# A change to a kernel

A Trainium2 kernel in raw Bass. Each change is traced through the code before it is run; then its result is given, and at the end why.

## The inputs

From the reference program:

~~~python
D_MODEL = 2048
BATCH = 1
SEQ = 256
DEPTH = 2
N_MEM = 256
EPS = 1e-6
N_EVEN = (DEPTH + 1) // 2
N_ODD = DEPTH // 2
SB_HEADS = 4
SB_HEAD_DIM = 256
SB_WIDTH = SB_HEADS * SB_HEAD_DIM
SB_BLOCK = 128
SB_MASK_VALUE = -1e4
POOL_WINDOWS = (2, 4, 8, 16)
POOL_GROUPS = len(POOL_WINDOWS)
POOL_WIDTH = D_MODEL - SB_WIDTH
POOL_GROUP_DIM = POOL_WIDTH // POOL_GROUPS
EVEN_IN = 3 * SB_WIDTH + POOL_WIDTH
GLA_HEADS = 4
GLA_KEY_DIM = D_MODEL // 2
GLA_VAL_DIM = D_MODEL
GLA_HK = GLA_KEY_DIM // GLA_HEADS
GLA_HV = GLA_VAL_DIM // GLA_HEADS
GLA_GATE_RANK = 16
GLA_GATE_NORMALIZER = 16.0
GLA_CHUNK = 64
ODD_IN = 2 * GLA_KEY_DIM + 2 * GLA_VAL_DIM + GLA_GATE_RANK
X_HEADS = 4
X_HEAD_DIM = D_MODEL // X_HEADS
D_FF = -(-8 * D_MODEL // (3 * 256)) * 256
kernel_name = "stickbreak_pool_gla_hybrid_trunk"
F32 = jnp.float32
_drawn_inputs = setup_inputs
def setup_inputs(seed: int = 0) -> dict:
    key = jax.random.key(seed)
    ks = jax.random.split(key, 20)
    def nrm(k, shape, fan_in):
        return jax.random.normal(k, shape, F32) * (fan_in ** -0.5)
    D = D_MODEL
    return {
        "x": jax.random.normal(ks[0], (BATCH, SEQ, D), F32),
        "mem": jax.random.normal(ks[1], (BATCH, N_MEM, D), F32),
        "norms": 1.0 + 0.1 * jax.random.normal(ks[2], (DEPTH, 6, D), F32),
        "mem_norm": 1.0 + 0.1 * jax.random.normal(ks[3], (D,), F32),
        "even_w_in": nrm(ks[4], (N_EVEN, D, EVEN_IN), D),
        "pool_w": nrm(ks[5], (N_EVEN, POOL_GROUPS, POOL_GROUP_DIM, POOL_GROUP_DIM), POOL_GROUP_DIM),
        "pool_scale": 1.0 + 0.1 * jax.random.normal(ks[6], (N_EVEN, POOL_WIDTH), F32),
        "even_w_out": nrm(ks[7], (N_EVEN, D, D), D),
        "odd_w_in": nrm(ks[8], (N_ODD, D, ODD_IN), D),
        "gla_gate_w": nrm(ks[9], (N_ODD, GLA_GATE_RANK, GLA_KEY_DIM), GLA_GATE_RANK),
        "gla_gate_b": 0.1 * jax.random.normal(ks[10], (N_ODD, GLA_KEY_DIM), F32),
        "gla_gnorm": 1.0 + 0.1 * jax.random.normal(ks[11], (N_ODD, GLA_HV), F32),
        "odd_w_out": nrm(ks[12], (N_ODD, GLA_VAL_DIM, D), GLA_VAL_DIM),
        "xattn_wq": nrm(ks[13], (DEPTH, D, D), D),
        "xattn_wk": nrm(ks[14], (DEPTH, D, D), D),
        "xattn_wv": nrm(ks[15], (DEPTH, D, D), D),
        "xattn_wo": nrm(ks[16], (DEPTH, D, D), D),
        "ffn_w_gate": nrm(ks[17], (DEPTH, D, D_FF), D),
        "ffn_w_up": nrm(ks[18], (DEPTH, D, D_FF), D),
        "ffn_w_down": nrm(ks[19], (DEPTH, D_FF, D), D_FF),
    }
def setup_inputs(seed=0):
    import zlib
    import numpy as np
    out = dict(_drawn_inputs(seed))
    spreads = {}
    factors = {}
    for name, (base, spread) in spreads.items():
        noise = np.random.default_rng([zlib.crc32(name.encode()), seed]).standard_normal(out[name].shape)
        drawn = base * np.exp(spread * noise) if base else spread * noise
        out[name] = __import__('jax').numpy.asarray(drawn.astype(out[name].dtype))
    for name, factor in factors.items():
        out[name] = (out[name] * factor).astype(out[name].dtype)
    return out
~~~

## The kernel

This version passes the check below. Parts that the changes do not touch are left out, as marked.

~~~python
from collections import namedtuple
from contextlib import ExitStack
import concourse.bass as bass
from concourse import mybir
F32 = mybir.dt.float32
F32R = mybir.dt.float32r
ALU = mybir.AluOpType
ACT = mybir.ActivationFunctionType
AX_X = mybir.AxisListType.X
P = 128
NB = 512
EPS = 1e-6
MASKED = -1e4
CHUNK = 2048
W_SLOTS = 4
HALF = CHUNK // 2
WIDE = 5
WORK = 4
SUMMED = 11
B11, B12, B22, B21 = 0, 1, 2, 3
Strip = namedtuple("Strip", "c n g a u")
def build(nc, x, mem, norms, mem_norm, even_w_in, pool_w, pool_scale, even_w_out, odd_w_in, gate_w,
          gate_b, gnorm, odd_w_out, wq, wk, wv, wo, w_gate, w_up, w_down, out):
    T, D = x.shape
    MT = T // P
    KT = D // P
    FF = w_gate.shape[2]
    FT = FF // P
    LAYERS = norms.shape[0]
# ... lines 30 to 34 left out
    XH, XD = 4, D // 4
    assert (T, D, MT, KT, LAYERS) == (256, 2048, 2, 16, 2) and FF % NB == 0
    plan = {}
# ... lines 38 to 43 left out
        before = 4 * g - sum(1 for k in loaded_sums if k < g)
# ... lines 45 to 137 left out
    def set_count(l, i, s):
        return SET_ROUNDS * l + 1 + SETS * i + SET_ORDER.index(s) + 1
# ... lines 140 to 146 stand in the diff
        return 16 * (RELOADS.index(name) + 1)
    def turn_counts(name, i):
        pl, k = (plan["gla_qk_end"], 0) if name == "gla_qk" and i else (plan[name], i)
        return pl["r"] + k, pl["rf"] + k
    def roots_until(pre):
        return 2 if pre == "mem_norm" else 4 + 4 * (TURNS.index(pre) + 1)
    def strip_of(name, i=0):
        return plan[name]["strips"][i]
    def sums_used(name, i):
        return strip_of(name, i).c + 6 + W_SLOTS
    def cut(w, s):
        return w.rearrange("(s k p) n -> s p k n", s=4, p=P)[s]
    with ExitStack() as ctx:
        cursor = [(nc.sbuf_base + 31) // 32 * 32]
        def place(name, shape, dt, offset):
            return nc.alloc_sbuf_tensor_at(name, [P] + shape, dt, offset=offset)
# ... lines 163 to 169 left out
        def sem(name):
            return ctx.enter_context(nc.semaphore(name))
        KB = 1024
        wide = [sb(f"wide{k}", [CHUNK]) for k in range(WIDE)]
        w_hi = sb("w_hi", [W_SLOTS, CHUNK], F32R)
        w_sum = place("w_sum", [W_SLOTS, CHUNK], F32, cursor[0])
# ... lines 176 to 182 stand in the diff
        area = cursor[0]
        cursor[0] += 56 * KB
# ... lines 185 to 201 left out
        xg = place("xg", [MT, D], F32, area + 16 * KB)
# ... lines 203 to 211 stand in the diff
        sp_t = place("sp_t", [SBH, 384], F32, area + 38 * KB)
# ... lines 213 to 252 left out
        part = sb("part", [MT])
# ... lines 254 to 269 left out
        ps = ctx.enter_context(nc.psum_tensor("ps", [P, 8, NB], F32))
        kv_dram = nc.dram_tensor("kv_scratch", (LAYERS, 2, P, KT * T), F32, kind="Internal").ap()
        x_dram = nc.dram_tensor("x_scratch", (P, MT * D), F32, kind="Internal").ap()
# ... lines 273 to 282 left out
        x_kept = sem("x_kept")
        x_back = sem("x_back")
        hi_done = sem("hi_done")
        lo_done = sem("lo_done")
        w_used = sem("w_used")
        m0_done = sem("m0_done")
        bank_free = [sem(f"bank_free{i}") for i in range(8)]
        work_full = [None] * WORK + [sem(f"work_full{i}") for i in range(WORK, 8)]
# ... lines 291 to 294 left out
        pv_done = sem("pv_done")
# ... lines 296 to 302 stand in the diff
        pw_in = sem("pw_in")
# ... lines 304 to 360 left out
        hi_ev_at, n_ev = {}, 0
        for name, banks in ([("mem_norm", 8), ("pre_mix0", 8), ("sb_pv", 4), ("pool_map", 8), ("pre_x0", 8),
                             ("x_pv0", 8), ("pre_ff0", 8), ("pre_mix1", 8), ("gla_t", 8), ("pre_x1", 8),
                             ("x_pv1", 8), ("pre_ff1", 8)]):
# ... lines 365 to 419 left out
                    strips("gla_qk", odd_w_in)
                    strips("gla_v", odd_w_in, 2 * GH * GK)
                    strips("gla_r", odd_w_in, 2 * GH * GK + GH * GV)
                    strips("mix_out1", odd_w_out)
# ... lines 424 to 441 left out
        def _(pool):
# ... lines 443 to 467 left out
            def spill_x(xs):
                for m in range(MT):
                    pool.wait_ge(x_done, xs - 1 + m)
                    pool.dma_start(x_dram[:, m * D:(m + 1) * D], xres[:, m, :]).then_inc(x_kept, 16)
            def reload_x(kept, used):
                pool.wait_ge(x_kept, kept_count(kept))
                pool.wait_ge(w_used, used)
                pool.dma_start(xres[:].rearrange("p m n -> p (m n)"), x_dram).then_inc(x_back, 16)
# ... lines 476 to 487 left out
            load_gain(norms[0, 0])
# ... lines 489 to 496 stand in the diff
            for t in range((2 << 3) - 1):
# ... lines 498 to 522 left out
            for l in range(LAYERS):
                if l == 0:
                    load_pre_gain(norms[0, 2])
                    pool.wait_ge(w_used, sums_used("sb_vu", 1))
                    pool.dma_start(xres[:], x.rearrange("(m p) n -> p m n", p=P)).then_inc(x_again, 16)
                    pool.wait_ge(bank_free[7], plan["pool_map"]["r"] + 2)
                    load_gain(norms[0, 1])
                else:
# ... lines 531 to 535 left out
                    for t, q0 in ((0, 0), (1, P)):
                        part = gla_sc[:, :, t, q0:T]
# ... lines 538 to 543 left out
                    pool.wait_ge(gnorm_used, 1)
                    load_gain(norms[1, 1])
# ... lines 546 to 553 stand in the diff
                else:
                    pool.wait_ge(w_used, sums_used("mix_out0", 1))
# ... lines 556 to 565 stand in the diff
                reload_x(f"x_out{l}", sums_used(f"x_out{l}", 1))
                turn_roots()
                spill_x(2 * (3 * l + 2))
                for st in plan[f"gu{l}"]["strips"][1:]:
# ... lines 570 to 579 left out
                pool.wait_ge(w_used, strip_of(f"down{l}", 1).c + B_CHUNK + 6 + W_SLOTS)
# ... lines 581 to 596 left out
        def _(act):
# ... lines 598 to 608 left out
            def split_halves(st, s, halves=range(2)):
# ... lines 610 to 616 left out
                for h in halves:
                    if c == 0 and h:
                        landed(0)
                    part = slice(h * HALF, (h + 1) * HALF)
                    nc.scalar.activation(w_hi[:, c % W_SLOTS, part], src[:, part], ACT.Copy).then_inc(hi_done, 1)
            nothing = lambda: None
# ... lines 623 to 707 left out
            def round_transposes(name, m, chunks=(0,) * 4):
                pl = plan[name]
                for b in range(4):
                    if chunks[b]:
                        act.wait_ge(w_used, chunks[b] + W_SLOTS)
                    act.wait_ge(work_full[WORK + b], pl["rf"] + m + 1)
                    nc.scalar.activation(
                        act_hi[:, 4 * b:4 * b + 4, m * P:(m + 1) * P],
                        ps[:, WORK + b, :].rearrange("p (k t) -> p k t", t=P), ACT.Copy).then_inc(hi_ev, 1)
            def take_m0(st, q, dst, scale=None):
                def run():
                    act.wait_ge(m0_done, st.a + q + 1)
                    nc.scalar.activation(dst, ps[:, 2 * q, :], ACT.Copy, scale=by_token(scale, 0))\
                        .then_inc(bank_free[2 * q], 1)
                return run
            def take_both(st, q, reuse=(), scale=None):
                def run():
                    for m in range(MT):
                        if m == 0:
                            act.wait_ge(m0_done, st.a + q + 1)
                            for free in reuse:
                                act.wait_ge(*free)
                        else:
                            act.wait_ge(w_used, st.c + 4 * q + 4 + W_SLOTS)
                        nc.scalar.activation(nat[:, q, m, :], ps[:, 2 * q + m, :], ACT.Copy,
                                             scale=by_token(scale, m))\
# ... lines 734 to 740 stand in the diff
                        act.wait_ge(rstd_done, roots_until(pre))
                for i, st in enumerate(pl["strips"]):
# ... lines 743 to 748 stand in the diff
                                .then_inc(bank_free[b], 1)
                        return run
                    def reuse(q, i=i):
                        return ((work_full[WORK + 2 * q + 1], pl["rf"] + i),) if pl["rf"] + i else ()
# ... lines 753 to 811 left out
            def output(name, st_next, nxt):
                st, st1 = plan[name]["strips"]
                rest8(st)
                left_squares = lambda: (square_banks([(0, 0)], 0), square_banks([(1, 0)], 1))
                def take_right():
                    for m in range(MT):
                        if m == 0:
                            act.wait_ge(m0_done, st.a + 2)
                        else:
                            act.wait_ge(w_used, st.c + 8 + W_SLOTS)
                        cols, bank = slice(NB, 2 * NB), ps[:, 2 + m, :]
                        nc.scalar.activation(y[:, m, cols], bank, ACT.Copy)
                        nc.scalar.activation(hx[:, m, cols], bank, ACT.Square, accum_out=ssq_part[:, m, 1:2])                            .then_inc(bank_free[2 + m], 1)
                if st1.g is None:
                    lead(st1, left_squares, lambda: (square_banks([(2, 1)], 0), square_banks([(3, 1)], 1)))
                    rest8(st1, before_7=lambda: (square_banks([(0, 2)], 0), square_banks([(1, 2)], 1)))
                else:
                    lead(st1, left_squares, take_right, lambda: token_hi(name))
                    rest11(st1, y[:, 0, 3 * NB:], y[:, 1, 3 * NB:])
                return turn(st_next, last_quad(st1), nxt, st1.g is not None)
# ... lines 832 to 866 left out
            def x_square(m):
                def run():
                    act.wait_ge(x_in, 16)
                    square_x(m, y, hx)
                return run
            for l in range(LAYERS):
                if l:
                    act.wait_ge(kv_out[2 * l - 2], 16)
                mv = plan[f"mv{l}"]["strips"]
                if l == 0:
                    take_k = transposed("mk0", kx, mv[0], before_9=x_square(0),
                                        at_end=x_square(1), scale=rst_mem, pre="mem_norm")
                else:
                    take_k = transposed(f"mk{l}", kx, mv[0], scale=rst_mem, pre="mem_norm")
                def store_k():
                    pl = plan[f"mk{l}"]
                    for b in range(WORK, 8):
# ... lines 884 to 890 stand in the diff
                    round_transposes("pre_mix0", 0, (c + 7, c + 7, c + 10, c + 11))
                natural(mv[1], vx, 2 * NB, strip_of("mk1" if l == 0 else "sb_qk"), store_k, scale=rst_mem,
# ... lines 893 to 906 stand in the diff
                            nc.scalar.activation(zs[:, h, :], ps[:, WORK + h, 0:384], ACT.Copy, scale=SBD ** -0.5)\
# ... lines 908 to 922 left out
                    for b in (4, 6):
                        act.wait_ge(work_full[b], pl["rf"] + 1)
# ... lines 925 to 929 left out
                else:
                    def gate_rank():
                        act.wait_ge(gate_in, 16 * 4)
                        nc.scalar.activation(
                            gw_hi[:].rearrange("p k (r j) -> p k r j", j=RANK),
                            gw_raw[:].unsqueeze(2).broadcast_to([P, KT, 5, RANK]), ACT.Copy).then_inc(gw_done, 1)
# ... lines 936 to 943 left out
                    def gate_parts():
                        for t in range(8):
                            b, j = WORK + t // 2, t % 2
                            part = ps[:, b, j * T:(j + 1) * T]
# ... lines 948 to 959 left out
                    take_k = transposed("gla_qk", qk, v_strips[0], late, scale=rst, pre="pre_mix1", at_lead=gate_rank,
                                        before_8=root_row, before_9=rank_hi, at_end=gate_parts,
                                        behind_left=gate_logs)
# ... lines 963 to 1023 left out
                    split(nxt, 2)
                    silu_r(1, 1)
# ... lines 1026 to 1042 stand in the diff
                        nc.scalar.activation(px[:, h, m, :], ps[:, WORK + h, m * T:(m + 1) * T], ACT.Exp,
                                             bias=xmax[:, h, m:m + 1], scale=xs_scale[:, m:m + 1],
# ... lines 1045 to 1052 stand in the diff
                late = output(f"x_out{l}", strip_of(f"gu{l}"), f"pre_ff{l}")
                pl = plan[f"gu{l}"]
                gu = pl["strips"]
                def silu(i):
                    for m in range(MT):
                        if m == 0:
                            act.wait_ge(m0_done, gu[i].a + 1)
                        elif i == 0:
                            act.wait_ge(w_used, gu[i].c + 4 + W_SLOTS)
                        else:
                            act.wait_ge(w_used, gu[i].c + 9 + W_SLOTS)
                        if i < 2:
                            act.wait_ge(bank_free[2 + m], gu[i].u + 1)
# ... lines 1066 to 1069 left out
                def take_mid(i):
                    for b in range(WORK, 8):
                        act.wait_ge(work_full[b], pl["rf"] + i + 1)
                    nc.scalar.activation(mid[:, 4 * i:4 * i + 4, :], ps[:, WORK:8, 0:T], ACT.Copy)\
                        .then_inc(mid_taken, 1)
                rest8(gu[0], late, lambda: (act.wait_ge(rstd_done, roots_until(f"pre_ff{l}")), silu(0)))
                lead(gu[1], before_2=lambda: token_hi(f"gu{l}"))
                for i in range(1, STRIPS):
                    taken = l * 2 * (STRIPS - 1) + 2 * (i - 1)
                    rest11(gu[i], q_sb[:], p5_sb[:], ((prod_done, taken),) if taken else (),
                           before_9=lambda: take_mid(i - 1))
# ... lines 1081 to 1165 left out
        def _(dve):
# ... lines 1167 to 1303 left out
            def rest_transposes(name, m, banks=range(4)):
                e0 = hi_ev_at[name]
                for b in banks:
                    dve.wait_ge(hi_ev, e0 + 4 * m + b + 1)
# ... lines 1308 to 1311 left out
            def take_m1(st, q, dst, scale=None):
                def run():
                    dve.wait_ge(w_used, st.c + 4 * q + 4 + W_SLOTS)
                    src = ps[:, 2 * q + 1, :]
                    ins = nc.vector.tensor_copy(dst, src) if scale is None else \
# ... lines 1317 to 1329 stand in the diff
                                .then_inc(bank_free[b], 1)
                        return run
                    nx = pl["strips"][i + 1] if i == 0 else nxt
                    if st.g is None:
                        first_sums, other_sums = token_adds(name)
                        rest8(st, nothing, other_sums, lambda: (before_6(), first_sums()) if name == "gla_qk" else
                              (first_sums(), before_6()))
# ... lines 1337 to 1342 stand in the diff
                    before_5 = take_last if i else lambda: (take_last(), second())
                return before_5
            def natural(st, dst, col, nxt, before_5=nothing, before_7=nothing, before_1=nothing, at_end=nothing,
# ... lines 1346 to 1367 left out
            def x_update(m):
                nc.vector.scalar_tensor_tensor(out=xres[:, m, :], in0=y[:, m, :], scalar=rstd[:, m:m + 1],
                                               in1=xres[:, m, :], op0=ALU.mult, op1=ALU.add).then_inc(x_done, 1)
# ... lines 1371 to 1390 left out
            def turn(st, last, nxt, known=False, summed=False, x_ready=(), fresh=False, first_row_zero=False):
# ... lines 1392 to 1414 left out
                def late():
# ... lines 1416 to 1471 left out
            def output(name, st_next, nxt, x_ready, x_again_ready=(), first_row_zero=False):
                strips = plan[name]["strips"]
                first, second = strips
                def scale(i, q):
                    def run():
                        for m in range(MT):
                            if m == 0:
                                dve.wait_ge(m0_done, strips[i].a + q + 1)
                            else:
                                dve.wait_ge(w_used, strips[i].c + 4 * q + 4 + W_SLOTS)
                            scaled_h(2 * q + m, m, 2 * i + q)
                            scaled_y(2 * q + m, m, 2 * i + q).then_inc(y_scaled, 1)
# ... lines 1484 to 1517 left out
                lead(second, scale(0, 0), nothing, lambda: token_lo(name))
                rest11(second, before_7=scale_right, before_9=lambda: snaps_to_banks(second, y[:, 0, 3 * NB:], y[:, 1, 3 * NB:]))
                for m in range(MT):
# ... lines 1521 to 1528 stand in the diff
                        sl = slice(first_tile + 2 * k, first_tile + 2 * k + 2)
                        nc.vector.tensor_tensor(act_lo[:, sl, :], ps[:, b, :].rearrange("p (k t) -> p k t", t=T),
                                                act_hi[:, sl, :].bitcast(F32), ALU.subtract)\
                            .then_inc(bank_free[b], 1)
                    else:
                        for j in range(2):
                            t = 2 * k + j
                            dve.wait_ge(hi_ev, e0 + 2 * k + 2)
                            ins = nc.vector.scalar_tensor_tensor(
                                out=act_lo[:, first_tile + t, :], in0=ps[:, b, j * T:(j + 1) * T],
                                scalar=scale[:, t:t + 1], in1=act_hi[:, first_tile + t, :].bitcast(F32),
                                op0=ALU.mult, op1=ALU.subtract)
                        ins.then_inc(bank_free[b], 1)
            first = strip_of("mk0")
            dve.wait_ge(work_full[4], plan["vec"]["rf"] + 1)
# ... lines 1544 to 1546 left out
            def rest_mem(b, halves):
                e0 = hi_ev_at["mem_norm"]
                for j in range(2):
                    bank = WORK + 2 * (b % 2) + j
                    dve.wait_ge(hi_ev, e0 + 2 * b + j + 1)
# ... lines 1552 to 1564 left out
            def x_normed(m):
                def run():
                    if m == 0:
                        gain_ready()
                        root_ready()
                    normed(m, y, gain)
                return run
            for l in range(LAYERS):
                if l:
                    dve.wait_ge(kv_out[2 * l - 2], 16)
                mv = plan[f"mv{l}"]["strips"]
                take_k = transposed(f"mk{l}", kx, mv[0], scale=rst_mem)
# ... lines 1577 to 1583 stand in the diff
                        before_3=(lambda: rest_transposes("pre_mix0", 0)) if l else nothing)
            for l in range(LAYERS):
                if l == 0:
# ... lines 1587 to 1589 left out
                    def band_less_one():
                        dve.wait_ge(consts_done, 8)
                        for k in range(MT):
                            part = band[:, :, k, k * P:(k + 1) * P]
                            nc.vector.tensor_tensor(part, part, ident[:].unsqueeze(1).broadcast_to([P, 4, P]),
                                                    ALU.subtract).then_inc(band_done, 1)
# ... lines 1596 to 1600 left out
                    def log_weights():
                        for h in range(SBH):
                            dve.wait_ge(work_full[WORK + h], plan["sb_sum"]["rf"] + 1)
# ... lines 1604 to 1616 left out
                else:
# ... lines 1618 to 1642 left out
                    take_k = transposed("gla_qk", qk, v_strips[0], late, scale=rst, at_lead=gate_rank,
                                        before_7=rank_scaled, before_9=rank_lo)
# ... lines 1645 to 1728 left out
                    def last_gate(m):
                        times_gate(m, 1, slice(3 * NB, 4 * NB)).then_inc(o_done, 1)
# ... lines 1731 to 1744 left out
                late = output(f"mix_out{l}", strip_of(f"xq{l}"), f"pre_x{l}",
                              ((x_again, 16) if l == 0 else (x_back, back_count("gla_qk")),),
                              ((x_back, back_count("mix_out1")) if l else (x_again, 32),), l == 0)
                def score_scales():
# ... lines 1749 to 1755 stand in the diff
                                                 AX_X, ALU.max))
                    nc.vector.tensor_tensor(xmax[:, h, :], xden[:, h, :], xs_less, ALU.mult)\
                        .then_inc(max_done, MT)
                def shares(h):
                    dve.wait_ge(exp_done, (l * XH + h) * MT + 2)
                    then(nc.vector.reciprocal(xrec[:, h, :], xden[:, h, :]))
                    for m in range(MT):
# ... lines 1763 to 1784 stand in the diff
                def times_up(m):
                    dve.wait_ge(bank_free[m], gu[0].u + 2)
                    if m == 0:
                        dve.wait_ge(m0_done, gu[0].a + 2)
                    else:
                        dve.wait_ge(w_used, gu[0].c + 8 + W_SLOTS)
# ... lines 1791 to 1793 left out
                def gather(i, taken=False):
                    if not taken:
                        right_banks(gu[i], (q_sb[:], p5_sb[:]))
                    dve.wait_ge(work_full[7], pl["rf"] + i)
                    for m, up in enumerate((q_sb, p5_sb)):
                        dve.wait_ge(bank_free[m], gu[i].u + 2)
                        dve.wait_ge(bank_free[2 + m], gu[i].u + 2)
# ... lines 1801 to 1926 left out
        def _(pe):
# ... lines 1928 to 1930 left out
            def mm(dst, lhs, rhs, start=True, stop=True, loose=False):
                return nc.tensor.matmul(dst, lhs, rhs, start=start, stop=stop, skip_group_check=loose)
# ... lines 1933 to 2077 left out
                def run(m):
                    if left_sem is None:
                        pe.wait_ge(ready_sem, n0 + m + 1)
                    for b in range(4):
                        if left_sem is not None and b % 2 == 0:
                            pe.wait_ge(*((ready_sem, n0 + m + 1) if b else (left_sem, m + 1)))
                        emptied(WORK + b, pl, m)
                        for k in range(4):
                            ins = nc.tensor.transpose(ps[:, WORK + b, k * P:(k + 1) * P],
                                                      src[:, m, (4 * b + k) * P:(4 * b + k + 1) * P], ident[:])
                        ins.then_inc(work_full[WORK + b], 1)
# ... lines 2089 to 2096 left out
            def transposed(name, source=None, sums_at=None, after_first=None, inside=(None,) * 3):
                pl = plan[name]
                for i, st in enumerate(pl["strips"]):
                    def turned(q, i=i):
                        return lambda: transpose_quad(name, i, q)
                    if st.g is None:
                        if source == "mem_norm":
                            opening_mem(st)
                        else:
                            opening(name, source, turned_by[source])
                        quad(st, 1, turned(0))
                    else:
                        strip11(st, sums_at, after_first, inside[0], turned(0), inside[1], inside[2])
                    after_first = turned(1)
                return after_first
            def output(name, nxt, opened=False, ready=None):
                first, second = plan[name]["strips"]
                if not opened:
                    quad(first, 0, ready=ready)
                quad(first, 1)
                if second.g is None:
                    quad(second, 0)
                    quad_by_tile(second, 1, at_end=next_norm(nxt))
                else:
                    strip11(second, name, at_end=next_norm(nxt))
# ... lines 2122 to 2177 left out
            for l in range(LAYERS):
# ... lines 2179 to 2235 left out
                else:
                    def rank():
# ... lines 2238 to 2244 left out
                        dst = ps[0:80, 4, 0:T]
# ... lines 2246 to 2309 left out
                            pe.wait_ge(bank_free[b], plan["pool_map"]["r"] + 2)
# ... lines 2311 to 2324 stand in the diff
                    pe.wait_ge(p_done, (l * XH + h) * MT + 2)
                    emptied(b, plan[f"x_pt{l}"])
# ... lines 2327 to 2329 left out
                                                      px[:, h, m, k * P:(k + 1) * P], ident[:])
# ... lines 2331 to 2352 stand in the diff
                for h in range(1, XH):
                    weighted(h)
                def weighed(s):
                    for g in (2 * s, 2 * s + 1):
                        pe.wait_ge(bank_free[g % 4], plan[f"x_pv{l}"]["u"] + g // 4 + 2)
                output(f"x_out{l}", f"pre_ff{l}", ready=weighed)
                pu = plan[f"gu{l}"]
                gu = pu["strips"]
                def transpose_mid(i):
                    for m in range(MT):
                        if i == 0:
                            pe.wait_ge(bank_free[2 + m], gu[0].u + 2)
# ... lines 2365 to 2446 left out
~~~

## The check

Each version is built for the chip and then run in the instruction-level simulator with its race detector on. The run must end, and the outputs must be finite and agree with the reference within bounds. A version can fail by a data race, a semaphore race, a deadlock, NaN or inf, wrong values, a read of memory that it has not written, or a refusal by the build. The simulator fills memory that was never written with NaN and refuses most reads of bytes that still belong to an earlier tile. The race detector takes semaphore waits and drains, with what follows from them, as order. Queue order serves between TensorE's matmuls and transposes, except in the row-tile case below; on another engine it does not order a compute instruction's write after an earlier compute instruction's read, whatever the distance. It also counts as data races, when nothing orders them, two engines on one PSUM bank and 32-partition quadrant, reads included; two matmuls from different row tiles of one tiling mode into one bank and quadrant; and two Pool instructions in which different Q7 cores both read or both write the same 16 partitions, the cores being counted from each operand's start partition. A wait on an engine's compute instruction covers its earlier compute instructions. Most reads of SBUF or PSUM bytes last written under another tensor's name are refused, padding included.

## Change 1, to the kernel above

~~~diff
--- before.py
+++ after.py
@@ -140,7 +140,7 @@
     def added_by(name, i):
         return 2 * (ADDED.index(name) + i + 1)
     SPILLS = ["x_out0", "gu0", "gla_qk", "x_out1", "gu1"]
-    RELOADS = ["x_out0", "gu0", "gla_qk", "mix_out1", "x_out1", "gu1"]
+    RELOADS = ["x_s0", "x_out0", "gu0", "gla_qk", "mix_out1", "x_s1", "x_out1", "gu1"]
     def kept_count(name):
         return 32 * (SPILLS.index(name) + 1)
     def back_count(name):
@@ -176,7 +176,9 @@
         w_lo = sb("w_lo", [W_SLOTS, CHUNK], F32R)
         xres_at = cursor[0]
         xres = sb("xres", [MT, D])
+        act_hi_at = cursor[0]
         act_hi = sb("act_hi", [KT, T], F32R)
+        act_lo_at = cursor[0]
         act_lo = sb("act_lo", [KT, T], F32R)
         stage_at = cursor[0]
         nat = sb("nat", [2, MT, NB])
@@ -203,9 +205,16 @@
         hx = place("hx", [MT, D], F32, area + 32 * KB)
         kx = place("kx", [KT, T], F32, area + 16 * KB)
         vx = place("vx", [MT, D], F32, area + 32 * KB)
-        qx = place("qx", [KT, T], F32, area)
+        q_hi = place("q_hi", [KT, T], F32R, area)
+        q_lo = place("q_lo", [KT, T], F32R, xres_at)
+        k_lo = place("k_lo", [KT, T], F32R, area + 16 * KB)
+        k_hi = place("k_hi", [KT, T], F32R, area + 32 * KB)
+        v_raw = place("v_raw", [2 * XH, MT, T], F32, act_lo_at)
+        v_hi = place("v_hi", [2 * XH, MT, T], F32R, act_hi_at)
+        v_lo = place("v_lo", [2 * XH, MT, T], F32R, act_lo_at)
         px = place("px", [XH, MT, T], F32, area + 48 * KB)
-        pxt = place("pxt", [XH, MT, T], F32, area + 16 * KB)
+        pxt_hi = place("pxt_hi", [XH, MT, T], F32R, area + 16 * KB)
+        pxt_lo = place("pxt_lo", [XH, MT, T], F32R, area + 32 * KB)
         qk = place("qk", [KT, T], F32, area)
         vu = place("vu", [MT, D], F32, area + 16 * KB)
         zs = place("zs", [SBH, 384], F32, area + 32 * KB)
@@ -296,7 +305,14 @@
         gain_in = sem("gain_in")
         pre_gain_in = sem("pre_gain_in")
         kv_out = [sem(f"kv_out{i}") for i in range(2 * LAYERS)]
-        kv_in = sem("kv_in")
+        k_in = sem("k_in")
+        v_in = [sem(f"v_in{h}") for h in range(4)]
+        q_rounded = sem("q_rounded")
+        k_rounded = sem("k_rounded")
+        k_split = sem("k_split")
+        v_rounded = sem("v_rounded")
+        v_split = sem("v_split")
+        pt_rounded = sem("pt_rounded")
         small_in = sem("small_in")
         gate_in = sem("gate_in")
         gnorm_in = sem("gnorm_in")
@@ -489,8 +505,8 @@
             roots([0, 1])
             pool.wait_ge(h_done, 2)
             pool.wait_ge(work_full[7], plan[f"mk{LAYERS - 1}"]["rf"] + 2)
-            for s_kv in kv_out:
-                pool.wait_ge(s_kv, 16)
+            for k, s_kv in enumerate(kv_out):
+                pool.wait_ge(s_kv, 16 * (1 + k % 2))
             for g in range(4):
                 nc.gpsimd.memset(band[:, g, :, :], 1.0 / (2 << g)).then_inc(pool_step, 1)
             pool.wait_ge(pool_step, 3 + 4)
@@ -546,8 +562,8 @@
                     load_pre_gain(norms[1, 2])
                     reload_x("gla_qk", sums_used("gla_r", 1))
                     pool.wait_ge(o_done, MT)
-                for s_kv in kv_out:
-                    pool.wait_ge(s_kv, 16)
+                for k, s_kv in enumerate(kv_out):
+                    pool.wait_ge(s_kv, 16 * (1 + k % 2))
                 if l:
                     sum_f4("mix_out1", 1, odd_w_out)
                     reload_x("gla_qk", sums_used("mix_out1", 1))
@@ -556,10 +572,15 @@
                     pool.dma_start(xres[:], x.rearrange("(m p) n -> p m n", p=P)).then_inc(x_again, 16)
                 turn_roots()
                 pool.wait_ge(h_done, 2 * NORMS.index(f"pre_x{l}") + 2)
-                pool.dma_start(kx[:].rearrange("p k t -> p (k t)"), kv_dram[l, 0]).then_inc(kv_in, 16)
+                pool.dma_start(kx[:].rearrange("p k t -> p (k t)"), kv_dram[l, 0]).then_inc(k_in, 16)
                 spill_x(2 * (3 * l + 1))
-                pool.wait_ge(w_used, sums_used(f"xq{l}", 1))
-                pool.dma_start(vx[:].rearrange("p m n -> p (m n)"), kv_dram[l, 1]).then_inc(kv_in, 16)
+                pool.wait_ge(w_used, strip_of(f"xq{l}", 1).c + SUMMED + W_SLOTS)
+                for h in range(XH):
+                    pool.dma_start(v_raw[:, 2 * h:2 * h + 2, :, :].rearrange("p g m n -> p (g m n)"),
+                                   kv_dram[l, 1][:, 1024 * h:1024 * (h + 1)]).then_inc(v_in[h], 16)
+                pool.wait_ge(x_kept, kept_count(f"x_out{l}"))
+                pool.wait_ge(work_full[WORK + XH - 1], plan[f"x_s{l}"]["rf"] + 1)
+                pool.dma_start(xres[:].rearrange("p m n -> p (m n)"), x_dram).then_inc(x_back, 16)
                 pool.wait_ge(pv_done, 8 * (l + 1))
                 load_pre_gain(norms[l, 4])
                 load_gain(norms[l, 3])
@@ -734,7 +755,7 @@
                             .then_inc(bank_free[2 * q + m], 1)
                 return run
             def transposed(name, dst, nxt, before_5=nothing, second=nothing, scale=None, pre=None, at_lead=nothing,
-                           before_8=nothing, before_9=nothing, at_end=nothing, behind_left=nothing):
+                           before_8=nothing, before_9=nothing, at_end=nothing, behind_left=nothing, split_t=False):
                 pl = plan[name]
                 def first_use():
                     if scale is not None:
@@ -743,6 +764,13 @@
                     def take_t(q, i=i):
                         def run():
                             b = WORK + 2 * q
+                            if split_t:
+                                for b, k in ((b, 8 * i + 4 * q), (b + 1, 8 * i + 4 * q + 2)):
+                                    act.wait_ge(work_full[b], turn_counts(name, i)[1] + 1)
+                                    nc.scalar.activation(dst[:, k:k + 2, :],
+                                                         ps[:, b, :].rearrange("p (k t) -> p k t", t=T), ACT.Copy)\
+                                        .then_inc(q_rounded, 1)
+                                return
                             act.wait_ge(work_full[b], turn_counts(name, i)[1] + 1)
                             nc.scalar.activation(dst[:, 8 * i + 4 * q:8 * i + 4 * q + 2, :],
                                                  ps[:, b, :].rearrange("p (k t) -> p k t", t=T), ACT.Copy)\
@@ -884,7 +912,7 @@
                         act.wait_ge(bank_free[b], pl["r"] + 3)
                     act.dma_start(kv_dram[l, 0], kx[:].rearrange("p k t -> p (k t)")).then_inc(kv_out[2 * l], 16)
                 if l:
-                    act.wait_ge(kv_out[2 * l - 1], 16)
+                    act.wait_ge(kv_out[2 * l - 1], 16 * MT)
                 natural(mv[0], vx, 0, mv[1], take_k, scale=rst_mem)
                 def round_x():
                     c = mv[1].c
@@ -893,14 +921,16 @@
                         before_3=round_x if l else nothing)
                 for b in range(4):
                     act.wait_ge(bank_free[b], mv[1].u + 2)
-                act.dma_start(kv_dram[l, 1], vx[:].rearrange("p m n -> p (m n)")).then_inc(kv_out[2 * l + 1], 16)
+                for m in range(MT):
+                    act.dma_start(kv_dram[l, 1].rearrange("p (g m n) -> p m g n", m=MT, n=T)[:, m, :, :],
+                                  vx[:, m, :].rearrange("p (g n) -> p g n", n=T)).then_inc(kv_out[2 * l + 1], 16)
             for l in range(LAYERS):
                 if l == 0:
                     round_transposes("pre_mix0", 1)
                     vu_strips = plan["sb_vu"]["strips"]
                     take_k = transposed("sb_qk", qk, vu_strips[0])
-                    for s_kv in kv_out:
-                        act.wait_ge(s_kv, 16)
+                    for k, s_kv in enumerate(kv_out):
+                        act.wait_ge(s_kv, 16 * (1 + k % 2))
                     def scores():
                         for h in range(SBH):
                             act.wait_ge(work_full[WORK + h], plan["sb_z"]["rf"] + 1)
@@ -1026,17 +1056,32 @@
                     split(nxt, 3)
                     round_transposes("gla_t", 1)
                 late = output(f"mix_out{l}", strip_of(f"xq{l}"), f"pre_x{l}")
-                take_q = transposed(f"xq{l}", qx, strip_of(f"x_out{l}"), late)
+                def round_k(i):
+                    def run():
+                        act.wait_ge(k_in, 16 * (l + 1))
+                        act.wait_ge(w_used, sums_used(f"xq{l}", 1))
+                        nc.scalar.activation(k_hi[:, 8 * i:8 * i + 8, :], kx[:, 8 * i:8 * i + 8, :], ACT.Copy)\
+                            .then_inc(k_rounded, 1)
+                    return run
+                take_q = transposed(f"xq{l}", q_hi, strip_of(f"x_out{l}"), late, before_9=round_k(0),
+                                    at_end=round_k(1), split_t=True)
                 act.wait_ge(xs_ready, 2 * (l + 1))
                 def take_pt(h):
                     act.wait_ge(work_full[WORK + h], plan[f"x_pt{l}"]["rf"] + 1)
-                    nc.scalar.activation(pxt[:, h, :, :], ps[:, WORK + h, :].rearrange("p (k t) -> p k t", t=T), ACT.Copy)\
-                        .then_inc(bank_free[WORK + h], 1)
+                    nc.scalar.activation(pxt_hi[:, h, :, :], ps[:, WORK + h, :].rearrange("p (k t) -> p k t", t=T),
+                                         ACT.Copy).then_inc(pt_rounded, 1)
+                def round_v(h):
+                    act.wait_ge(v_in[h], 16 * (l + 1))
+                    nc.scalar.activation(v_hi[:, 2 * h:2 * h + 2, :, :], v_raw[:, 2 * h:2 * h + 2, :, :], ACT.Copy)\
+                        .then_inc(v_rounded, 1)
                 for h in range(XH):
                     if h == 0:
                         take_q()
+                    if h == 2:
+                        round_v(0)
                     if h == 3:
                         take_pt(0)
+                        take_pt(1)
                     for m in range(MT):
                         k = (l * XH + h) * MT + m
                         act.wait_ge(max_done, k + 1)
@@ -1045,8 +1090,13 @@
                                              accum_out=xden[:, h, m:m + 1]).then_inc(exp_done, 1)
                     act.wait_ge(exp_done, (l * XH + h) * MT + 2)
                     act.sem_inc(bank_free[WORK + h], 1)
+                round_v(1)
                 take_pt(2)
+                take_pt(3)
+                round_v(2)
                 for g in range(8):
+                    if g == 2:
+                        round_v(3)
                     act.wait_ge(pv_done, 8 * l + g + 1)
                     nc.scalar.activation(act_hi[:, 2 * g:2 * g + 2, :], ps[:, g % 4, :].rearrange("p (k t) -> p k t", t=T),
                                          ACT.Copy).then_inc(hi_ev, 1)
@@ -1317,13 +1367,24 @@
                         nc.vector.tensor_scalar(dst, src, scale[:, 1:2], None, ALU.mult)
                     ins.then_inc(bank_free[2 * q + 1], 1)
                 return run
+            q_taken = [0]
             def transposed(name, dst, nxt, before_6=nothing, second=nothing, scale=None, at_lead=nothing,
-                           before_7=nothing, before_9=nothing):
+                           before_7=nothing, before_9=nothing, at_end=nothing, q_hi=None, q_free=None):
                 pl, before_5 = plan[name], before_6
                 for i, st in enumerate(pl["strips"]):
                     def take_t(q, i=i):
                         def run():
                             b = WORK + 2 * q + 1
+                            if q_hi is not None:
+                                dve.wait_ge(*q_free)
+                                for b, k in ((b - 1, 8 * i + 4 * q), (b, 8 * i + 4 * q + 2)):
+                                    q_taken[0] += 1
+                                    dve.wait_ge(q_rounded, q_taken[0])
+                                    nc.vector.tensor_tensor(dst[:, k:k + 2, :],
+                                                            ps[:, b, :].rearrange("p (k t) -> p k t", t=T),
+                                                            q_hi[:, k:k + 2, :].bitcast(F32), ALU.subtract)\
+                                        .then_inc(bank_free[b], 1)
+                                return
                             dve.wait_ge(work_full[b], turn_counts(name, i)[1] + 1)
                             nc.vector.tensor_copy(dst[:, 8 * i + 4 * q + 2:8 * i + 4 * q + 4, :],
                                                   ps[:, b, :].rearrange("p (k t) -> p k t", t=T))\
@@ -1337,6 +1398,7 @@
                         lead(nx, take_t(0), at_lead, lambda: token_lo(name))
                     else:
                         rest11(st, before_5, before_7, before_9)
+                        at_end()
                         lead(nx, nothing, lambda: (right_banks(st, (nat[:, 1, 0, :], nat[:, 1, 1, :]), scale),
                                                    take_t(0)()))
                     take_last = take_t(1)
@@ -1521,8 +1583,8 @@
                     dve.wait_ge(bank_free[m], second.u + 1)
                 return turn(st_next, last_quad(second), nxt, True, True, x_again_ready,
                             first_row_zero=first_row_zero)
-            def rest_tiles(name, banks, first_tile, scale=None):
-                e0 = hi_ev_at[name]
+            def rest_tiles(name, banks, first_tile, scale=None, skipped=0):
+                e0 = hi_ev_at[name] + skipped
                 for k, b in enumerate(banks):
                     if scale is None:
                         dve.wait_ge(hi_ev, e0 + k + 1)
@@ -1577,7 +1639,7 @@
                 if l == 0:
                     take_last, take_k = take_k, lambda: (take_last(), x_roots())
                 if l:
-                    dve.wait_ge(kv_out[2 * l - 1], 16)
+                    dve.wait_ge(kv_out[2 * l - 1], 16 * MT)
                 natural(mv[0], vx, 0, mv[1], take_k, nothing if l else x_normed(0), scale=rst_mem)
                 natural(mv[1], vx, 2 * NB, strip_of("mk1" if l == 0 else "sb_qk"), nothing,
                         nothing if l else x_normed(1), scale=rst_mem,
@@ -1749,7 +1811,16 @@
                     root_ready()
                     nc.vector.tensor_scalar(xs_scale, rst, XD ** -0.5, None, ALU.mult).then_inc(xs_ready, 1)
                     nc.vector.tensor_scalar(xs_less, rst, -XD ** -0.5, None, ALU.mult).then_inc(xs_ready, 1)
-                take_q = transposed(f"xq{l}", qx, strip_of(f"x_out{l}"), late, second=score_scales)
+                def rest_k(i):
+                    def run():
+                        dve.wait_ge(k_rounded, 2 * l + i + 1)
+                        nc.vector.tensor_tensor(k_lo[:, 8 * i:8 * i + 8, :], kx[:, 8 * i:8 * i + 8, :],
+                                                k_hi[:, 8 * i:8 * i + 8, :].bitcast(F32), ALU.subtract)\
+                            .then_inc(k_split, 1)
+                    return run
+                take_q = transposed(f"xq{l}", q_lo, strip_of(f"x_out{l}"), late, second=score_scales,
+                                    before_9=rest_k(0), at_end=rest_k(1), q_hi=q_hi,
+                                    q_free=(x_kept, kept_count(f"x_out{l}")))
                 def largest(h):
                     dve.wait_ge(work_full[WORK + h], plan[f"x_s{l}"]["rf"] + 1)
                     then(nc.vector.tensor_reduce(xden[:, h, :], ps[:, WORK + h, :].rearrange("p (m t) -> p m t", t=T),
@@ -1763,22 +1834,36 @@
                         nc.vector.tensor_scalar(px[:, h, m, :], px[:, h, m, :], xrec[:, h, m:m + 1], None, ALU.mult)\
                             .then_inc(p_done, 1)
                 def take_pt(h):
-                    dve.wait_ge(work_full[WORK + h], plan[f"x_pt{l}"]["rf"] + 1)
-                    nc.vector.tensor_copy(pxt[:, h, :, :], ps[:, WORK + h, :].rearrange("p (k t) -> p k t", t=T))\
+                    dve.wait_ge(pt_rounded, XH * l + h + 1)
+                    nc.vector.tensor_tensor(pxt_lo[:, h, :, :],
+                                            ps[:, WORK + h, :].rearrange("p (k t) -> p k t", t=T),
+                                            pxt_hi[:, h, :, :].bitcast(F32), ALU.subtract)\
                         .then_inc(bank_free[WORK + h], 1)
+                def rest_v(h):
+                    dve.wait_ge(v_rounded, XH * l + h + 1)
+                    part = slice(2 * h, 2 * h + 2)
+                    nc.vector.tensor_tensor(v_lo[:, part, :, :], v_raw[:, part, :, :],
+                                            v_hi[:, part, :, :].bitcast(F32), ALU.subtract).then_inc(v_split, 1)
                 largest(0)
                 take_q()
                 shares(0)
                 largest(1)
                 shares(1)
+                rest_v(0)
                 largest(2)
+                take_pt(0)
+                shares(2)
                 take_pt(1)
-                shares(2)
                 largest(3)
                 shares(3)
+                rest_v(1)
+                take_pt(2)
                 take_pt(3)
-                rest_tiles(f"x_pv{l}", [k % 4 for k in range(8)], 0)
-                late = output(f"x_out{l}", strip_of(f"gu{l}"), f"pre_ff{l}", (),
+                rest_v(2)
+                rest_tiles(f"x_pv{l}", [0, 1], 0)
+                rest_v(3)
+                rest_tiles(f"x_pv{l}", [2, 3, 0, 1, 2, 3], 4, skipped=2)
+                late = output(f"x_out{l}", strip_of(f"gu{l}"), f"pre_ff{l}", ((x_back, back_count(f"x_s{l}")),),
                               ((x_back, back_count(f"x_out{l}")),))
                 pl = plan[f"gu{l}"]
                 gu = pl["strips"]
@@ -2311,14 +2396,16 @@
                 output(f"mix_out{l}", f"pre_x{l}", l == 1, mixed)
                 turn_q = transposed(f"xq{l}", f"pre_x{l}", f"xq{l}")
                 pl = plan[f"x_s{l}"]
-                pe.wait_ge(kv_in, 32 * (l + 1))
+                pe.wait_ge(k_split, 2 * (l + 1))
                 def scored(h):
                     b = WORK + h
                     emptied(b, plan[f"x_s{l}"])
                     for m in range(MT):
-                        for d in range(4):
-                            ins = mm(ps[:, b, m * T:(m + 1) * T], qx[:, 4 * h + d, m * P:(m + 1) * P],
-                                     kx[:, 4 * h + d, :], d == 0, d == 3)
+                        for q_part, k_part in ((q_hi, k_hi), (q_lo, k_hi), (q_hi, k_lo)):
+                            for d in range(4):
+                                ins = mm(ps[:, b, m * T:(m + 1) * T], q_part[:, 4 * h + d, m * P:(m + 1) * P],
+                                         k_part[:, 4 * h + d, :], q_part is q_hi and k_part is k_hi and d == 0,
+                                         k_part is k_lo and d == 3)
                     ins.then_inc(work_full[b], 1)
                 def turn_shares(h):
                     b = WORK + h
@@ -2331,22 +2418,24 @@
                     ins.then_inc(work_full[b], 1)
                 def weighted(h):
                     pe.wait_ge(bank_free[WORK + h], plan[f"x_pt{l}"]["r"] + 2)
+                    pe.wait_ge(v_split, XH * l + h + 1)
                     for g in (2 * h, 2 * h + 1):
                         b = g % 4
                         pe.wait_ge(bank_free[b], plan[f"x_pv{l}"]["u"] + g // 4 + 1)
                         for d in range(2):
-                            t = 2 * g + d
-                            for k in range(2):
-                                ins = mm(ps[:, b, d * T:(d + 1) * T], vx[:, k, t * P:(t + 1) * P],
-                                         pxt[:, h, k, :], k == 0, k == 1)
+                            for v_part, p_part in ((v_hi, pxt_hi), (v_lo, pxt_hi), (v_hi, pxt_lo)):
+                                for k in range(MT):
+                                    ins = mm(ps[:, b, d * T:(d + 1) * T], v_part[:, g, k, d * P:(d + 1) * P],
+                                             p_part[:, h, k, :], v_part is v_hi and p_part is pxt_hi and k == 0,
+                                             p_part is pxt_lo and k == 1)
                         ins.then_inc(pv_done, 1)
                 scored(0)
                 turn_q()
                 scored(1)
                 scored(2)
                 turn_shares(0)
+                scored(3)
                 turn_shares(1)
-                scored(3)
                 turn_shares(2)
                 weighted(0)
                 turn_shares(3)
~~~

### Trace

1. The diff, in order:
- `RELOADS` gains `x_s0` and `x_s1`, moving every `back_count`.
- `act_hi_at` and `act_lo_at` are recorded.
- `qx` and `pxt` give way to hi/lo pairs. `k_lo` shares bytes with `kx`, `q_lo` with `xres`, `k_hi` with `hx`/`vx`, `v_hi` with `act_hi`, and `v_raw`/`v_lo` with `act_lo`.
- `kv_in` gives way to `k_in` and `v_in[0..3]`. Six handshake semaphores are added.
- Waits on odd `kv_out` become 32, since the v store is split into two DMAs.
- Pool loads v in four pieces and reloads `xres` after the scores.
- ACT and DVE `transposed` get split modes. `round_k`/`rest_k`, `round_v`/`rest_v` and rounding of pt are added.
- `rest_tiles` gets `skipped`, and `x_out` gets an `x_ready`.
- PE runs three products for scores and for pv, and `scored(3)` moves ahead of `turn_shares(1)`.

2. Counts of `x_back`. Printed Pool order is `x_s0`, then `x_out0`. Layer 1 has two reloads (`gla_qk`, then the one after `sum_f4("mix_out1"...)`), then `x_s1`, `x_out1`. With gu0 third, the list gives x_s0=16, x_out0=32, gu0=48, gla_qk=64, mix_out1=80, x_s1=96, x_out1=112, gu1=128, matching the issue order. DVE now waits 16 for x_s0 at the start of `output`. Could the second reload fill that count? It needs `sums_used("x_out0", 1)`, and those chunks need DVE's `token_lo` within that same `output`. The wait's place inside `output` is left out.

3. The v store. Per m the DRAM view `"p (g m n) -> p m g n"` at m is [P, 8, 256], and `vx[:, m, :]` viewed as (g n) is [P, 8, 256]. Together they cover 8·2·256 = 4096 elements. Two increments of 16 give 32. The printed waits are `16 * (1 + k % 2)`: k=0 gives 16, k=1 gives 32, k=3 gives 32. DVE and ACT use `16 * MT` = 32 on `2 * l - 1`. All wait for the full total, so partial DMA counts do no harm.

4. The v load. For h=0 columns 0..1023 fill g=0,1; for h=3 columns 3072..4095 fill g=6,7. The lhs `v_part[:, g, k, d*P:...]` is column 256g+128d = tP with t=2g+d, as in the old code. The load overwrites `act_lo`, which the xq matmuls read. Pool waits for `strip_of(xq,1).c + 11 + 4`. By the code's convention (`c + 4*q + 4 + W_SLOTS` after 4q+4 chunks), all 11 chunks are used by then. `v_hi` over `act_hi` is written after `v_in[h]`, hence after the same point.

5. Does pv output destroy v still to be read? `act_hi[2g:2g+2]` is 2 KiB at 2g KiB. `v_hi[g]` is 2·256·4 = 2 KiB at the same offset. ACT writes it after `pv_done` ≥ 8l+g+1, which PE raises after all products of g. `act_lo` follows `hi_ev`. With g=0,1 written before `round_v(3)`, that call touches only g=6,7. No overlap.

6. k. `round_k(0)` waits `k_in` 16(l+1) and `sums_used(xq,1)`, the same threshold that formerly protected area+32 KiB before the vx load. It sits before chunk 9 and needs chunks 0..5 consumed. ACT and DVE have both passed those, so nothing circular arises. `rest_k` writes `k_lo` exactly over the half of `kx` that ACT has read, and DVE reads that half as the in-place operand. The other half still carries the name `kx` for `round_k(1)`. The subtraction has equal addresses and patterns, so it is not the partial overlap the Trainium skill's VectorE page warns about.

7. q. ACT increments `q_rounded` for banks 4,5,6,7 per strip; `q_taken` counts 1..8, then 9..16 in layer 1, in the same order. DVE tiles: i=0,q=0 gives bank 4 tiles 0,1 and bank 5 tiles 2,3; i=1,q=1 gives bank 6 tiles 12,13 and bank 7 tiles 14,15. Each bank is freed once, by DVE, after ACT's read. The two engines never overlap in a bank, as the PSUM page demands.

8. `q_lo` lands on `xres`. DVE waits `x_kept` ≥ 32 (l=0) or 128 (l=1), the full count of both spill DMAs. Could that block? Pool's spill needs `x_done`, raised by `x_update`. `late` is handed in as `before_6` and runs in strip 0, before `take_t(0)`. The body of `late` is left out; nothing printed makes the spill depend on a q tile.

9. Does PE read q too early? It waits `k_split`, which precedes the last q pieces. `scored(0)` also needs bank 4 emptied, so DVE has done i=1,q=0's first piece; head 0 needs only tiles 0..3. `scored(1)` has tiles 4..7, done earlier. Head 2 needs tiles 8..11; `scored(2)` waits for bank 6, freed in the final q=1 piece after bank 5. Head 3 needs tile 15; bank 7 closes it.

10. `pxt` over k. `pxt_hi[h]` is 2 KiB at 2h KiB; `k_lo` head h takes 4 KiB at 4h KiB. pxt 0,1 overlay head 0 and pxt 2,3 overlay head 1. `take_pt(0)` waits for `turn_shares(0)`, issued after `scored(2)` on TensorE, whose matmuls complete in program order. `pxt_lo` over `k_hi` has the same geometry and comes later.

11. Deadlock walk.
- PE: s0, turn_q, s1, s2, ts0, s3, ts1, ts2, w0, ts3.
- ACT: q, exp0, exp1, round_v0, exp2, pt0, pt1, exp3, round_v1, pt2, pt3, round_v2, pv.
- DVE: L0, q, sh0, L1, sh1, rest_v0, L2, pt0, sh2, pt1, L3.

exp2 needs L2, which needs round_v0, earlier on ACT. DVE pt1 needs ACT pt1, which needs ts1, which follows s3; s3 needs only bank 7 from q. L3 then releases exp3, then sh3, and ts3 follows w0, which needs v_split 1 and DVE pt0. Later, DVE tiles 0..3 come before rest_v3, and ACT's round_v3 sits at g=2 after hi_ev 1,2. `skipped=2` gives e0+3..e0+8 for tiles 4..15. All close.

12. Bank counts. x_s is freed by ACT's `sem_inc` and x_pt by one DVE increment for each h; formerly ACT 0,2 and DVE 1,3. The total is unchanged.

13. Matmul flags. Scores start only on hi·hi d=0 and stop on q_hi·k_lo d=3. pv starts on k=0 of the first pair and stops on k=1 of the last. The second group in a bank opens after the first has finished, and clearing bits keeps its data. All operands are F32R, written by rounding or subtraction.

14. `xres` reload. Pool waits `work_full[7]` at x_s, so head 3's reads of `q_lo` are over. The bytes return under the name `xres`, and DVE waits for them. The later spill into `x_dram` waits on `x_done`, which follows that DVE wait. Whether ACT's `token_hi` touches these bytes is in left-out lines.

15. Forecast: no printed line leaves a fault. The riskiest new access is `q_lo` over `xres`, closed before by `q_free` and after by `work_full[WORK + XH - 1]`. Residual risk lies in the unseen parts of `output` and `turn`. A pass is expected.

Verdict before the run: it passes the check (chance of passing: 82 in 100).

### Result

The version passed the check. It also gave the right result on a Trainium2 chip.

## Why change 1 passed

A near version read memory that it had not written, or went out of bounds:

~~~text
RuntimeError: Attempt to read data for sbuf tensor xres_57 (id: 14) accessed memory that's potentially conflicting with
  - q_lo_82 (line 162, 
~~~

From that version to this one:

~~~diff
--- before.py
+++ after.py
@@ -141,5 +141,5 @@
         return 2 * (ADDED.index(name) + i + 1)
     SPILLS = ["x_out0", "gu0", "gla_qk", "x_out1", "gu1"]
-    RELOADS = ["x_out0", "gu0", "gla_qk", "mix_out1", "x_out1", "gu1"]
+    RELOADS = ["x_s0", "x_out0", "gu0", "gla_qk", "mix_out1", "x_s1", "x_out1", "gu1"]
     def kept_count(name):
         return 32 * (SPILLS.index(name) + 1)
@@ -579,4 +579,7 @@
                     pool.dma_start(v_raw[:, 2 * h:2 * h + 2, :, :].rearrange("p g m n -> p (g m n)"),
                                    kv_dram[l, 1][:, 1024 * h:1024 * (h + 1)]).then_inc(v_in[h], 16)
+                pool.wait_ge(x_kept, kept_count(f"x_out{l}"))
+                pool.wait_ge(work_full[WORK + XH - 1], plan[f"x_s{l}"]["rf"] + 1)
+                pool.dma_start(xres[:].rearrange("p m n -> p (m n)"), x_dram).then_inc(x_back, 16)
                 pool.wait_ge(pv_done, 8 * (l + 1))
                 load_pre_gain(norms[l, 4])
@@ -1861,5 +1864,5 @@
                 rest_v(3)
                 rest_tiles(f"x_pv{l}", [2, 3, 0, 1, 2, 3], 4, skipped=2)
-                late = output(f"x_out{l}", strip_of(f"gu{l}"), f"pre_ff{l}", (),
+                late = output(f"x_out{l}", strip_of(f"gu{l}"), f"pre_ff{l}", ((x_back, back_count(f"x_s{l}")),),
                               ((x_back, back_count(f"x_out{l}")),))
                 pl = plan[f"gu{l}"]
~~~

The easiest place to break is the residual. `q_lo` is placed at `xres_at`, so the low part of q destroys all of `xres`, which DVE still reads in the `x_out{l}` output work.

The near version had no reload right after the scores. It gave `output(f"x_out{l}", ...)` an empty `()` as `x_ready`, and its remaining `x_out{l}` reload, which only `x_again_ready` waits for, comes later. Its message says a read of `xres_57` met bytes of `q_lo_82`. The reading instruction is not named, and the lines of `output` that use `x_ready` are left out. The deciding rule is the check's: most reads of SBUF or PSUM bytes last written under another tensor's name are refused. The bytes really were q remainders, so it is more than a naming matter.

Here Pool waits `kept_count(f"x_out{l}")`, so `x_dram` holds the spilled residual. It then waits on `work_full[WORK + XH - 1]`, so `scored(3)` has finished reading `q_lo`, and reloads `xres`. DVE is given `(x_back, back_count(f"x_s{l}"))`, 16 in layer 0 and 96 in layer 1. The new `RELOADS` entries keep later counts in step. The kernel before the change kept q in `qx` at `area`, so nothing overwrote `xres` there.

The trace in hindsight. The forecast was right. Step 14 decided it, with the counts of step 2 and the entry guard of step 8: the reload returns the bytes to `xres` after head 3 is scored and before DVE's output work. Step 15 named this overlay as the riskiest access, and the near version's message confirms it.

Steps 2, 8, 9 and 14 leaned on left-out lines: where `output` and `turn` place the `x_ready` wait, the body of `late`, `emptied`, and what `token_hi` touches. The pass settles these for the simulator; the chip run showed a right result only.

To carry over. When a new tensor is laid over a long-lived one, check that a saved copy is complete before the overwrite, that it is reloaded after the last read of the overlay, and that the next reader waits for that reload with every cumulative count renumbered.
